# A change to a kernel

A Trainium2 kernel in Tile. Each change is traced through the code before it is run; then its result is given, and at the end why.

## The inputs

From the reference program:

~~~python
D_MODEL = 1024
BATCH = 1
SEQ = 128
DEPTH = 2
DEC_BATCH = 1
DEC_SEQ = 512
PAST_LEN = 128
GRID_W = 64
NORM_EPS = 1e-6
NEG_BIG = -1e30
LB_EPS = 1e-6
A_HEADS = 4
A_DK = 128
A_DV = 128
A_CHUNK = 64
SHORT_CONV = 5
B_HEADS = 4
B_DK = 128
B_DV = 128
B_CHUNK = 32
C_QHEADS = 8
C_KVHEADS = 2
C_GROUP = C_QHEADS // C_KVHEADS
C_HD = 64
C_WINDOW = 128
C_BLOCK = 128
ROPE_THETA = 10000.0
N_BRANCH = 3
BRANCH_W = 512
D_FF = 2816
FFN_CONV = 3
A_QK_W = A_HEADS * A_DK
A_V_W = A_HEADS * A_DV
B_K_W = B_HEADS * B_DK
B_V_W = B_HEADS * B_DV
C_Q_W = C_QHEADS * C_HD
C_KV_W = C_KVHEADS * C_HD
SPLIT_SIZES = (A_QK_W, A_QK_W, A_V_W, A_V_W, 2 * A_HEADS, 2 * A_HEADS,
               B_K_W, B_V_W, 2 * B_K_W, B_V_W,
               C_Q_W, C_KV_W, C_KV_W,
               N_BRANCH * D_MODEL)
SPLIT_POINTS = tuple(np.cumsum(SPLIT_SIZES)[:-1].tolist())
D_IN = int(sum(SPLIT_SIZES))
kernel_name = 'hybrid_diffusion_trunk_step'
~~~

The reference program's inputs, by name, type and shape:

~~~text
x_prompt: float32 [1, 128, 1024]
x_sample: float32 [1, 512, 1024]
state_delta: float32 [1, 2, 2, 4, 128, 128]
state_hgrn: float32 [1, 2, 2, 4, 128, 128]
cache_k: float32 [1, 2, 128, 2, 64]
cache_v: float32 [1, 2, 128, 2, 64]
c: float32 [1, 1024]
c_ctx: float32 [1024]
ada_w: float32 [2, 1024, 6144]
ada_b: float32 [2, 6144]
norm1_w: float32 [2, 1024]
w_in: float32 [2, 1024, 8464]
conv_a: float32 [2, 5, 1536]
a_log: float32 [2, 2, 4]
dt_bias: float32 [2, 2, 4]
norm_a: float32 [2, 128]
lb_logits: float32 [2, 2, 512]
norm_b: float32 [2, 128]
q_norm: float32 [2, 64]
k_norm: float32 [2, 64]
sink: float32 [2, 8]
w_branch: float32 [2, 3, 512, 1024]
w_out: float32 [2, 1024, 1024]
norm2_w: float32 [2, 1024]
w_up: float32 [2, 1024, 5632]
conv_ffn: float32 [2, 3, 5632]
w_down: float32 [2, 2816, 1024]
~~~

## The kernel

This version passes the check below. Parts that the changes do not touch are left out, as marked.

~~~python
from contextlib import ExitStack
import numpy as np
import concourse.bass as bass
import concourse.tile as tile
from concourse import mybir
F32 = mybir.dt.float32
F32R = mybir.dt.float32r
BF16 = mybir.dt.bfloat16
I32 = mybir.dt.int32
AF = mybir.ActivationFunctionType
ALU = mybir.AluOpType
AX = mybir.AxisListType
PSUM = bass.MemoryType.PSUM
D = 1024
KD = 8
L = 2
TS = 512
TP = 128
T = TS + TP
DFF = 2816
NF = DFF // 128
EPS = 1e-6
NEG = -1e30
FF_GROUPS = ((0, 8), (8, 15), (15, 22))
NPAIR = 18
NEXTRA = 8
LEAD = 900.0
MARGIN = 150.0
NORM_MARGIN = 150.0
ENGS = ("pe", "act", "dve", "pool")
HOPS = np.array([[0.0, 197.0, 196.0, 300.0], [281.0, 143.0, 142.0, 300.0], [256.0, 128.0, 127.0, 300.0], [80.0, 80.0, 80.0, 0.0]])
EXTRA = {"delta": 0.0, "delta1": 0.0, "hgrn": 0.0, "attn": 0.0}
TBL = 1280.0
PRIO = {"norm": -1, "delta": 1, "delta1": 1, "ab": 0, "hgrn": 2, "attn": 3, "ada": 4}
C_ROOM = 4
NRAW = 4
NHI = 4
W_AT = 1
W_EARLY = 6
BLK = ((0, 256), (256, T))
SETS = {AF.Sqrt: ("sqrt",), AF.Exp: ("exp", "ln_exp"), AF.Tanh: ("exp", "sigmoid", "silu"), AF.Sigmoid: ("sigmoid",), AF.Silu: ("silu",),
        AF.Ln: ("ln", "ln_exp")}
MIX_ORDER = tuple((x[0], int(x[1])) for x in "a0 a1 b0 a2 b1 a3 b2 b3".split())
C_I, C_ONE, C_MISC, C_UI, C_LI, C_LS, C_US, C_LM, C_PERM, C_SWAP, C_BD, C_CP, C_COS = 0, 1, 2, 3, 4, 5, 6, 7, 14, 15, 16, 17, 19
C_SIN = C_COS + 4
N_CST = (C_SIN + 4) * 128
C_END = C_COS * 128
IN_COL = {"q": 0, "k": 512, "v": 1024, "ga": 1536, "ab": 2048, "qb": 2064, "ib": 2576,
# ... lines 49 to 53 left out
    def put(i, a):
        c[:, i * 128:i * 128 + a.shape[1]] = a
# ... lines 56 to 89 left out
    row, col = (pos // 64).astype(np.float32), (pos % 64).astype(np.float32)
# ... lines 91 to 95 left out
    def __init__(self, name, gen, serial=True):
        self.name, self.gen, self.serial = name, gen, serial
        self.now = 0.0
        self.cond = None
        self.done = False
    def blocked(self):
        if self.cond is not None:
            t = self.cond()
            if t is None:
                return True
            self.now = max(self.now, t)
            self.cond = None
        return False
class Chain:
    def __init__(self, trunk, items):
        self.items, self.stream = list(items), Stream("aux", None)
        self.stream.now = trunk.clk["pe"]
class Slots:
    def __init__(self, tiles):
        self.tiles = tiles
        self.free = [[True, True] for _ in tiles]
    def n_half(self):
        return sum(a + b for a, b in self.free)
    def n_pair(self):
        return sum(a and b for a, b in self.free)
    def half(self):
        for want in (1, 2):
            for i, f in enumerate(self.free):
                if sum(f) == want:
                    j = 0 if f[0] else 1
                    f[j] = False
                    return Half(self, i, j)
        raise RuntimeError("no slot")
    def pair(self):
        for i in range(len(self.free) - 1, -1, -1):
            if all(self.free[i]):
                self.free[i] = [False, False]
                return Pair(self, i)
        raise RuntimeError("no slot pair")
class Half:
    def __init__(self, pool, i, j):
        self.pool, self.i, self.j = pool, i, j
        self.ap = pool.tiles[i][:, j, :]
        self.c4 = self.ap.rearrange("p (c x) -> p c x", c=4)
    def release(self):
        assert not self.pool.free[self.i][self.j]
        self.pool.free[self.i][self.j] = True
class Pair:
    def __init__(self, pool, i):
        self.pool, self.i = pool, i
        self.ap = pool.tiles[i][:]
        self.c4 = self.ap.rearrange("p d (c x) -> p d c x", c=4)
    def release(self):
        assert self.pool.free[self.i] == [False, False]
        self.pool.free[self.i] = [True, True]
class View:
    def __init__(self, pair, j):
        self.ap, self.c4 = pair.ap[:, j], pair.c4[:, j]
def mix(t, m, first):
    (ps, pn), (s1, n1), (s0, n) = t.ap
    sign = -1 if first else 1
    return bass.AP(t.tensor, t.offset + (s1 if first else 0),
                   [[ps, pn], [2 * m * s0, n // (2 * m)], [sign * s1 + m * s0, 2], [s0, m]])
def mix_chunk(v, c, m, width=128):
    nb = width // (2 * m)
    return v[:, c * nb:(c + 1) * nb]
def swapped_factor(t, m, first_plane, first_odd):
    (ps, pn), (s1, n1), (s0, nb) = t.ap
    off = t.offset + (s1 if first_plane else 0) + s0
    step = (-s1 if first_plane else s1) - s0
    return bass.AP(t.tensor, off, [[ps, pn], [2 * s0, nb // 2], [step, 2], [0, m]])
def blocks(a, m):
    return a.rearrange("p (b h m) -> p b h m", h=2, m=m)
def by32(a):
    return a.rearrange("p (c g x) -> p c g x", g=4, x=32)
def bc(ap, axis, n):
    d = [list(x) for x in ap.ap]
    d.insert(axis, [0, n])
    return bass.AP(ap.tensor, ap.offset, d)
class Trunk:
    def __init__(self, ctx, tc, ins, outs):
        self.ctx, self.tc, self.nc = ctx, tc, tc.nc
        self.i, self.o = ins, outs
        self.clk = {"pe": 0.0, "dve": 0.0, "act": 0.0, "pool": 0.0, "sync": 0.0, "dma": 0.0}
        self.aux = []
        self.auxs = Stream("aux", None)
# ... lines 182 to 188 left out
    GRAIN = 32
    def _cells(self, ap):
# ... lines 191 to 202 left out
        if t is None:
            size = 1
            for x in h.shape[1:]:
                size *= x
            t = self.cells[key] = np.full((2 * len(ENGS), size // self.GRAIN + 2), -1e9)
        return t[:, max(lo, 0) // self.GRAIN:(hi - 1) // self.GRAIN + 1]
    def _ready(self, e, outs, ins):
        n = len(ENGS)
        m = np.full(2 * n, -1e9)
        for c in ins:
            np.maximum(m[:n], c[:n].max(axis=1), out=m[:n])
        for c in outs:
            np.maximum(m, c.max(axis=1), out=m)
        return float((np.maximum(m[:n], m[n:]) + HOPS[:, e]).max())
    def _go(self, eng, cost, outs, ins):
        e, n = ENGS.index(eng), len(ENGS)
        oc = [self._cells(a) for a in outs]
        ic = [self._cells(a) for a in ins]
        t = max(self.clk[eng], self._ready(e, oc, ic)) + cost
        self.clk[eng] = t
        for c in oc:
            c[e] = t
        for c in ic:
            np.maximum(c[n + e], t, out=c[n + e])
        s = self.cur
        s.now = max(s.now, t) if s.serial else t
    @staticmethod
    def _psum(ap):
        return ap.tensor.name.startswith(("sd", "mm"))
    @staticmethod
    def _n(ap):
        n = 1
        for x in ap.shape[1:]:
            n *= x
        return n
    def mm(self, out, lhsT, rhs, start=True, stop=True):
        n = self._n(rhs)
        if rhs.dtype == F32:
            c = 2 * max(n / 1.2 + 2, out.shape[0] / 1.2, 27)
        elif rhs.dtype == F32R and n < 256:
            c = max(n / 0.6, 27)
        else:
            c = max(n / 2.4 + 2, 27)
        if out.shape[0] <= 32:
            c = max(c / 4, 27)
        elif out.shape[0] <= 64:
            c = max(c / 2, 27)
        self._go("pe", c, [out], [lhsT, rhs])
        self.nc.tensor.matmul(out, lhsT, rhs, start=start, stop=stop)
    def tr(self, out, in_):
        self._go("pe", max(self._n(in_) / 1.2, 27) + 2, [out], [in_])
        k = in_.shape[0]
        self.nc.tensor.transpose(out, in_, self.c_i[:k, :k])
    def act(self, out, in_, func=AF.Copy, scale=1.0, bias=0.0, accum=None):
        c = 0.833 * self._n(in_) + (52 if self._psum(in_) else 93)
        kw = {}
        ins, outs = [in_], [out]
        if func in SETS and self.table not in SETS[func]:
            c += TBL
            self.table = SETS[func][0]
        if not isinstance(scale, float):
            c += 93
            ins.append(scale)
        if not isinstance(bias, float):
            c += 93
            ins.append(bias)
        if accum is not None:
            kw["accum_out"] = accum
            c += 60
            outs.append(accum)
        self._go("act", c, outs, ins)
        self.nc.scalar.activation(out=out, in_=in_, func=func, scale=scale, bias=bias, **kw)
    def cp(self, out, in_):
        self.act(out, in_, AF.Copy)
    def _dve(self, out, per, *ins):
        self._go("dve", per * self._n(out) + 65, [out], [a for a in ins if isinstance(a, bass.AP)])
    def tt(self, out, a, b, op):
        self._dve(out, 1.04, a, b)
        self.nc.vector.tensor_tensor(out, a, b, op=op)
    def mul(self, out, a, b):
        self.tt(out, a, b, ALU.mult)
    def add(self, out, a, b):
        self.tt(out, a, b, ALU.add)
    def sub(self, out, a, b):
        self.tt(out, a, b, ALU.subtract)
    def stt(self, out, a, s, b, op0, op1):
        self._dve(out, 1.04, a, s, b)
        self.nc.vector.scalar_tensor_tensor(out=out, in0=a, scalar=s, in1=b, op0=op0, op1=op1)
    def ts(self, out, a, s1, op0, s2=None, op1=None):
        self._dve(out, 1.04 if self._psum(a) else 0.52, a, s1, s2)
        if op1 is None:
            self.nc.vector.tensor_scalar(out, a, s1, None, op0=op0)
        else:
            self.nc.vector.tensor_scalar(out, a, s1, s2, op0=op0, op1=op1)
    def vcopy(self, out, in_):
        self._dve(out, 1.04 if self._psum(in_) else 0.52, in_)
        self.nc.vector.tensor_copy(out, in_)
    def vtr(self, out, in_):
        self._dve(out, 1.04, in_)
        self.nc.vector.transpose(out, in_)
    def recip(self, out, in_):
        self._dve(out, 6.5, in_)
        self.nc.vector.reciprocal(out, in_)
    def rmax(self, out, in_):
        self._go("dve", 1.04 * self._n(in_) + 65, [out], [in_])
        self.nc.vector.tensor_reduce(out, in_, axis=AX.X, op=ALU.max)
    def rsum(self, out, in_):
        self._go("dve", 1.04 * self._n(in_) + 65, [out], [in_])
        self.nc.vector.tensor_reduce(out, in_, axis=AX.X, op=ALU.add)
    def pred(self, out, mask, data):
        self._dve(out, 1.04, out, data)
        self.nc.vector.copy_predicated(out, mask, data)
    def dma(self, out, in_, queue="pool"):
        load = self.in_sbuf(out)
        e, n = ENGS.index("pool"), len(ENGS)
        c = self._cells(out if load else in_)
        t = max(self.clk[queue], self._ready(e, [c] if load else [], [] if load else [c])) + (1050.0 if queue == "pool" else 450.0)
        self.clk[queue] = t
        self.clk["dma"] = max(self.clk["dma"], t) + out.shape[0] * self._n(out) / 90.0
        t = self.clk["dma"] + 2000.0
        if load:
            c[e] = t
        else:
            np.maximum(c[n + e], t, out=c[n + e])
        (self.nc.gpsimd if queue == "pool" else self.nc.sync).dma_start(out=out, in_=in_)
        return t
    @staticmethod
    def in_sbuf(ap):
        return type(ap.tensor).__name__ != "DRamTensorHandle"
    def rsqrt_ops(self, out, x, t):
        ops = [lambda: self.ts(t.bitcast(I32), x.bitcast(I32), 1, ALU.logical_shift_right),
               lambda: self.ts(out.bitcast(I32), t.bitcast(I32), -1, ALU.mult, 0x5f3759df, ALU.add)]
        return ops + [lambda: self.mul(t, out, out),
                      lambda: self.stt(t, t, -0.5, x, ALU.mult, ALU.mult),
                      lambda: self.stt(out, t, 1.5, out, ALU.add, ALU.mult)] * 3
    def rsqrt(self, out, x, t):
        for op in self.rsqrt_ops(out, x, t):
            op()
    def psd(self):
        return self.rotating(self.sd, [128, 512], "sd", 4)
    def rotating(self, pool, shape, name, n_buf, dtype=F32, **kw):
        t = pool.tile(shape, dtype, name=name, **kw)
        n = self.rot[name] = self.rot.get(name, -1) + 1
        self.alias[t[:].tensor.name] = (name, n % n_buf)
        return t
    def chain(self, items):
        c = Chain(self, items)
        self.aux.append(c)
        return c
    def next_aux(self):
        best = None
        for c in self.aux:
            t = max(c.stream.now + 130.0, self.clk[c.items[0][0]])
            if best is None or t < best[0]:
                best = t, c
        return best
    def pump(self):
        while self.aux:
            t, c = self.next_aux()
            if t > self.clk["pe"] + LEAD:
                return
            self.run_aux(c)
    def run_aux(self, c):
        prev, self.cur = self.cur, c.stream
        c.items.pop(0)[1]()
        self.cur = prev
        if not c.items:
            self.aux.remove(c)
    def drain(self, *chains):
        while left := [c for c in (chains or self.aux) if c.items]:
            t, c = min(((max(c.stream.now + 130.0, self.clk[c.items[0][0]]), i, c) for i, c in enumerate(left)))[0::2]
            self.run_aux(c)
    def step(self, s):
        self.cur = s
        s.now = max(s.now, 0.0)
        try:
            c = next(s.gen)
        except StopIteration:
            s.done = True
            return
        s.now += EXTRA.get(s.name, 0.0)
        if c is not None:
            s.cond = c
    def drive(self):
        while not self.main.done:
# ... lines 388 to 390 left out
            if go:
                self.step(min(go, key=lambda s: (PRIO.get(s.name, 0), s.now)))
            elif not self.main.blocked():
                self.step(self.main)
            elif ready:
                s = min(ready, key=lambda s: s.now)
                self.clk["pe"] = max(self.clk["pe"], s.now)
                self.step(s)
# ... lines 399 to 403 left out
    def spawn(self, name, gen):
        s = Stream(name, gen)
        s.now = self.clk["pe"]
        self.sides.append(s)
        return s
    def half(self, *pools):
        for p in pools:
            if p.n_half():
                return p.half()
        raise RuntimeError("no slot")
    def pair(self, *pools):
        for p in pools:
            if p.n_pair():
                return p.pair()
        raise RuntimeError("no slot pair")
    def room(self, pairs, halves, *pools):
        def ok():
            np_ = sum(p.n_pair() for p in pools)
            return 0.0 if np_ >= pairs and sum(p.n_half() for p in pools) - 2 * pairs >= halves else None
        return ok
    def wait(self, *evs):
        return lambda: max(self.ev[e] for e in evs) if all(e in self.ev for e in evs) else None
    def post(self, ev):
        self.ev[ev] = self.cur.now if self.cur.serial else max(self.clk["act"], self.clk["dve"])
    def setup(self):
        tc, nc, ctx = self.tc, self.nc, self.ctx
        pool = lambda name, bufs=1, **kw: ctx.enter_context(tc.tile_pool(name=name, bufs=bufs, **kw))
        self.const = pool("const")
        self.hp = pool("h")
        self.wp = pool("w")
        self.mmp = pool("mmp", 2, space=PSUM)
        self.sd = pool("sdp", 4, space=PSUM)
        self.cst = self.const.tile([128, C_END], F32, name="cst")
        C = lambda i, n=1: self.cst[:, i * 128:(i + n) * 128]
        self.C = C
# ... lines 439 to 442 left out
        self.hh = self.hp.tile([128, KD, T], F32R, name="hh")
        self.hl = self.hp.tile([128, KD, T], F32R, name="hl")
        self.S = [self.const.tile([128, 648], F32, name=f"S{j}") for j in range(2)]
        self.Cv = [self.const.tile([128, 648], F32, name=f"Cv{j}") for j in range(4)]
        self.xspill = nc.dram_tensor("xspill", (128, KD, T), F32, kind="Internal").ap()
        self.pspill = nc.dram_tensor("pspill", (7, 128, 4, 128), F32, kind="Internal").ap()
        self.V = self.const.tile([128, 560], F32, name="V")
        self.mod = [self.const.tile([128, 48, 2], F32, name=f"mod{l}") for l in range(L)]
        self.a1 = [self.const.tile([128, KD, 2], F32, name=f"a1_{l}") for l in range(L)]
        self.a2 = [self.const.tile([128, KD, 2], F32, name=f"a2_{l}") for l in range(L)]
        self.bcv = self.const.tile([128, 176], F32, name="bcv")
        self.cT = self.const.tile([128, KD, 38], F32, name="cT")
        self.lb = self.const.tile([128, 2, 8], F32, name="lb")
        self.ident16 = self.const.tile([128, 128], BF16, name="ident16")
        self.mneg = self.const.tile([128, 2, 128], BF16, name="mneg")
        self.r5 = self.const.tile([128, 17], F32, name="r5")
        self.c_eps = self.r5[:, 15:16]
        nc.vector.memset(self.c_eps, EPS)
    def params(self, init):
        I = self.i
# ... lines 463 to 478 left out
        for gi, g in enumerate((g0, g1, g2, g3, g4, g5)):
            n = sum(x[2] for x in g)
            t = init.tile([128, 128], F32, name=f"prm{gi}")
# ... lines 482 to 492 left out
        bcr = self.bcr = init.tile([1, 176], F32, name="bcr")
# ... lines 494 to 497 left out
    def params_in(self, gi):
        t, n, col = self.prm[gi]
        ps = self.psd()
        self.tr(ps[:, :n], t[:n, :])
        self.cp(self.V[:, col:col + n], ps[:, :n])
    def params_rest(self, init):
# ... lines 504 to 516 left out
        e = init.tile([128, 2, 2, 4], F32, name="lbe")
        mx = init.tile([128, 2, 4], F32, name="lbm")
# ... lines 519 to 529 left out
    def zero_pads(self, S):
        self.nc.vector.memset(S[:, 0:2], 0.0)
        self.nc.vector.memset(S[:, 514:516], 0.0)
        self.nc.vector.memset(S[:, 644:646], 0.0)
    def cond_setup(self):
        self.nc.vector.memset(self.cT, 0.0)
        cond = self.V[:, 0:16].rearrange("p (c k) -> p k c", c=2)
        self.act(self.cT[:, :, 6:8], cond, AF.Silu)
    def load_x(self, xin, x, t):
        for q in range(2):
            ps = self.psd()
            for j in range(4):
                k = q * 4 + j
                self.tr(ps[:, j * 128:(j + 1) * 128], xin[t][:, k * 128:(k + 1) * 128])
            o = x[:, q * 4:q * 4 + 4, t * 128:(t + 1) * 128]
            i = ps.rearrange("p (j t) -> p j t", j=4)
            if q:
                self.cp(o, i)
            else:
                self.vcopy(o, i)
    def ada(self, l, chunks, raws, arows, gap=0.0, group=2):
        issued = 0
        at = []
        def issue():
            nonlocal issued
            if issued < len(chunks):
                j = chunks[issued]
                for g in range(4):
                    t = self.dma(raws[issued % len(raws)][g],
                                 self.i["ada_w"][l, g * 256:(g + 1) * 256, j * 256:(j + 1) * 256].rearrange("(k p) c -> p k c", p=128),
                                 "pool" if gap else "sync")
                at.append(t)
                issued += 1
        for _ in raws:
# ... lines 564 to 597 left out
    def ada_tiles(self, pool, sets):
        raws = [[pool.tile([128, 2, 256], F32, name=f"ar{i}_{g}") for g in range(4)] for i in range(sets)]
        return raws, [pool.tile([128, 256], F32, name=f"arows{i}") for i in range(2)]
    def wspecs(self):
        I = self.i
        out = []
        def w_in(l, c0, n=128):
            out.append((("in", l, c0), I["w_in"][l, :, c0:c0 + n], 8, n))
# ... lines 606 to 624 left out
        def a(h):
            o.extend(("in", IN_COL[n] + h * 128, 128) for n in "qkv")
            if h == 0:
                o.insert(2, ("in", IN_COL["ab"], 16))
        def b(h):
            o.extend(("in", IN_COL[n] + h * 128, 128) for n in ("qb", "ib", "ff", "fb"))
# ... lines 631 to 662 left out
    def w_issue(self):
        while self.w_dma < min(len(self.units), len(self.w_done) + NRAW):
            u = self.w_order[self.w_dma]
            key, h, src, kt, n, _ = self.units[u]
            raw = self.rotating(self.wp, [128, 4, 128], "wraw", NRAW, bufs=NRAW)
            if n < 128:
                self.nc.gpsimd.memset(raw[:, :kt, n:32], 0.0)
            self.dma(raw[:, :kt, :n], src[:128 * kt].rearrange("(k p) c -> p k c", p=128), "sync")
            self.w_rawt[u] = raw
            self.w_dma += 1
# ... lines 673 to 676 left out
        key, _, _, kt, n, own = self.units[u]
# ... lines 678 to 689 left out
        def go():
            raw = self.w_rawt.pop(u)
            if n < 128:
                self.cp(hi[:, :kt, :n].bitcast(F32), raw[:, :kt, :n])
            else:
                self.cp(hi[:, :kt, :n], raw[:, :kt, :n])
                self.sub(lo[:, :kt, :n], raw[:, :kt, :n], hi[:, :kt, :n].bitcast(F32))
            self.w_done.add(u)
# ... lines 698 to 700 left out
    def w_tick(self):
        while self.w_queue():
            pass
        if self.w_pend:
            prev, self.cur = self.cur, self.auxs
            self.w_pend.pop(0)()
            self.cur = prev
        self.w_issue()
    def w_take(self, key, h):
        u = self.w_use
        assert self.units[u][:2] == (key, h), (self.units[u][:2], key, h)
        while u not in self.w_done:
            self.w_tick()
        self.w_use += 1
        return self.w_hl.pop(u)
    def k_steps(self, ps, w, ah, al, k, kt, bs=(0, 1)):
        hi, lo = w
        for first, wt, av in ((True, hi, ah), (False, hi, al), (False, lo, ah)):
            for b in bs:
                c0, c1 = BLK[b]
                self.mm(ps[:, b, :c1 - c0], wt[:, k % 4, :], av[:, k, c0:c1], start=(k == 0 and first), stop=(k == kt - 1 and wt is lo))
    def mtile(self, key, ah, al, kt):
        ps = self.rotating(self.mmp, [128, 2, 512], "mm", 2)
        for k in range(kt):
            if k % 4 == 0:
                w = self.w_take(key, k // 4)
            self.k_steps(ps, w, ah, al, k, kt)
            if k % 4 == 3 or k == kt - 1:
                self.w_free += 1
            if k % 4 == W_AT or (k % 4 == 3 and self.w_pend):
                self.w_tick()
            yield None
        self.ps = ps
# ... lines 734 to 766 left out
    def s_view(a):
        return a[:, :, 0:256]
    @staticmethod
    def p_view(a):
        return a[:, 1, 256:384]
    @staticmethod
    def s2(a):
        return a.rearrange("p (a b) -> p a b", a=2)
    @staticmethod
    def ranges(b):
        return ((0, 256, 0),) if b == 0 else ((256, TS, 0), (TS, T, 1))
    def post_x(self, x, d, b):
        c0, c1 = BLK[b]
        s = self.N[0][:, c0:c1]
        if d == 0:
            self.act(s, x[:, d, c0:c1], AF.Square)
        else:
            sq = self.N[1 + d % 2][:, c0:c1]
            self.act(sq, x[:, d, c0:c1], AF.Square)
            if d < KD - 1:
                self.add(s, s, sq)
# ... lines 788 to 815 left out
        def scaled(k):
            for b in bs:
                t = self.N[1 + k % 2]
                for lo, hi, j in self.ranges(b):
                    self.stt(t[:, lo:hi], x[:, k, lo:hi], a[:, k, j:j + 1], self.N[0][:, lo:hi], ALU.mult, ALU.mult)
                    self.act(self.hh[:, k, lo:hi], t[:, lo:hi], AF.Identity, bias=sh[:, k, j:j + 1])
        def low(k):
            for b in bs:
                t = self.N[1 + k % 2]
                for lo, hi, j in self.ranges(b):
                    self.stt(self.hl[:, k, lo:hi], t[:, lo:hi], sh[:, k, j:j + 1], self.hh[:, k, lo:hi].bitcast(F32),
                             ALU.add, ALU.subtract)
                self.post((tag, k, b))
# ... lines 829 to 838 left out
    def first_tiles(self, keys, tag, by_row=False):
# ... lines 840 to 854 left out
        self.first = pss
    def conv(self, S, out, width, cols):
        o0 = 2 - width // 2
        n = 642
        def tap(j):
            def go():
                w = self.V[:, cols[j]:cols[j] + 1]
                src = S[:, o0 + j:o0 + j + n]
                if j == 0:
                    self.ts(out[:, :n], src, w, ALU.mult)
                else:
                    self.stt(out[:, :n], src, w, out[:, :n], ALU.mult, ALU.add)
            return "dve", go
        return [tap(j) for j in range(width)]
    def to_src(self, S, ps):
        self.cp(self.s2(S[:, 2:514]), self.s_view(ps))
        self.cp(S[:, 516:644], self.p_view(ps))
    def alpha_beta(self, l, ps):
# ... lines 873 to 877 left out
        yield None
        pt = self.psd()
        for t in range(5):
            self.mm(pt[:, t * 16:(t + 1) * 16], raw[:, t * 128:(t + 1) * 128], self.c_sum)
        pair.release()
        ab = sc["ab"]
        pv = pt[:, :80].rearrange("p (t j) -> p t j", t=5)
        for d in range(2):
            for half in range(2):
                o = ab[:, half, d]
                j0 = half * 8 + d * 4
                self.vcopy(o[:, 0:4, :], pv[:, 0:4, j0:j0 + 4].rearrange("p t h -> p h t"))
                self.vcopy(o[:, 4, :], pv[:, 4, j0:j0 + 4])
        self.act(sc["beta"], ab[:, 0], AF.Sigmoid)
        yield None
        al = ab[:, 1]
        for d in range(2):
            b = self.bcv[:, 16 + l * 8 + d * 4:16 + l * 8 + d * 4 + 4]
            self.add(al[:, d, 0:4, :], al[:, d, 0:4, :], bc(b, 2, 4))
            self.add(al[:, d, 4, :], al[:, d, 4, :], b)
        t0, t1, t2 = sc["t0"], sc["t1"], sc["t2"]
# ... lines 899 to 901 left out
        yield None
        self.act(t0, t0, AF.Exp, scale=-1.0)
        yield None
        self.ts(t1, t0, 1.0, ALU.add)
# ... lines 906 to 923 left out
        for d in range(2):
            b = self.bcv[:, l * 8 + d * 4:l * 8 + d * 4 + 4]
            self.stt(g[:, d, 0:4, :], t2[:, d, 0:4, :], -1.0, bc(b, 2, 4), ALU.mult, ALU.mult)
            self.stt(g[:, d, 4, :], t2[:, d, 4, :], -1.0, b, ALU.mult, ALU.mult)
        yield None
# ... lines 929 to 941 left out
    def delta(self, l, w, batches):
# ... lines 943 to 945 left out
        sl = (self.extra, self.slots)
        P, X, XT, kd = (self.pair(*sl) for _ in range(4))
        att, xs, vh = (self.half(*sl) for _ in range(3))
        ath, ph = View(P, 0), View(P, 1)
        attf, attb = View(kd, 0), View(kd, 1)
        yield self.wait(("scal", l))
        E = sc["ex"]
        for b in batches:
            if b == 4:
                yield self.wait(*[("A", l, h) for h in range(4)])
                yield self.room(0, 3, *sl)
                self.ain[4] = tuple(self.half(*sl) for _ in range(3))
                self.cur.now = max(self.from_spill(j, h.c4) for j, h in enumerate(self.ain[4]))
                yield None
# ... lines 960 to 970 left out
            for c in range(4):
                self.tr(pk[:, c * 128:(c + 1) * 128], k.c4[:, c])
            for c in range(4):
                self.tr(pq[:, c * 128:(c + 1) * 128], q.c4[:, c])
            for c in range(4):
                self.act(xs.c4[:, c], pk[:, c * 128:(c + 1) * 128], AF.Square, accum=ssk[:, c:c + 1])
            for c in range(4):
                self.act(xs.c4[:, c], pq[:, c * 128:(c + 1) * 128], AF.Square, accum=ssq[:, c:c + 1])
            self.mul(kd.c4, bc(pk.rearrange("p (c x) -> p c x", c=4), 1, 2), bc(es, 3, 128))
            nk = sc["nk"]
            rk = sc["rk"]
# ... lines 982 to 985 left out
            b0 = sc["b0"]
            self.mul(b0, beta, bc(ssk, 1, 2))
            self.ts(sc["cq"], ssq, EPS, ALU.add, 128.0 * EPS, ALU.mult)
            yield None
            pv = self.psd()
            for c in range(4):
                self.tr(pv[:, c * 128:(c + 1) * 128], v.c4[:, c])
            self.mul(vh.c4, pv.rearrange("p (c x) -> p c x", c=4), bc(nk, 2, 128))
            v.release()
            gl = X
            self.mul(gl.c4, bc(self.C(C_LS, 2).rearrange("p (d x) -> p d x", d=2), 2, 4), bc(g, 3, 128))
            yield None
            pd = self.psd()
            for c in range(4):
                o = pd[:, c * 128:(c + 1) * 128]
                self.mm(o, gl.c4[:, 0, c], self.c_ui, True, False)
                self.mm(o, gl.c4[:, 1, c], self.c_li, False, True)
            self.act(ph.ap, pd, AF.Exp)
            yield None
            pkk, pqk = self.psd(), self.psd()
            for c in range(4):
                self.mm(pkk[:, c * 128:(c + 1) * 128], k.c4[:, c], k.c4[:, c])
            for c in range(4):
                self.mm(pqk[:, c * 128:(c + 1) * 128], k.c4[:, c], q.c4[:, c])
            self.mul(ath.ap, pkk, ph.ap)
            self.mul(att.ap, pqk, ph.ap)
            small, phc = X.ap[:, 0, 0:128], ph.ap[:, 0:128]
            XC, XTC = (xs.ap[:, o:o + 256].rearrange("p (d n) -> p d n", d=2) for o in (0, 256))
            c32 = XC.rearrange("p d (c x) -> p d c x", c=4)
            self.mul(c32, bc(bc(self.C(C_CP)[:, 0:32], 1, 4), 1, 2), bc(b0, 3, 32))
            self.cp(XTC, XC)
            yield None
            for i in range(5):
                m = 1 << i
                pp = self.psd()[:, 0:128]
                e = mix(XC, m, 0)
                yt = mix(XTC, m, 1)
                for c in range(4):
                    for g in range(4):
                        r = slice(32 * g, 32 * g + 32)
                        self.mm(pp[r, c * 32:(c + 1) * 32], ath.c4[r, c, r], mix_chunk(e, c, m, 32)[r])
                self.mul(phc.rearrange("p (c x) -> p c x", c=4), pp.rearrange("p (c x) -> p c x", c=4),
                         bc(self.C(C_CP, 2)[:, 32 * i + 32:32 * i + 64], 1, 4))
                yield None
                px = self.psd()[:, 0:128]
                for c in range(4):
                    for g in range(4):
                        r = slice(32 * g, 32 * g + 32)
                        self.mm(px[r, c * 32:(c + 1) * 32], phc[r, c * 32:(c + 1) * 32], mix_chunk(yt, c, m, 32)[r])
                self.vtr(small, px)
                self.sub(yt, yt, blocks(px, m))
                self.sub(e, e, blocks(small, m))
                yield None
            for full, part in ((X, XC), (XT, XTC)):
                for d in range(2):
                    self.mul(by32(full.ap[:, d]), bc(part[:, d].rearrange("p (c x) -> p c x", c=4), 2, 4),
                             bc(by32(self.C(C_BD))[:, 0], 1, 4))
                yield None
            for i in (5, 6):
                m = 1 << i
                pp = self.psd()
                e = mix(X.ap, m, 0)
                yt = mix(XT.ap, m, 1)
                for c in range(4):
                    self.mm(pp[:, c * 128:(c + 1) * 128], ath.c4[:, c], mix_chunk(e, c, m))
                self.mul(ph.c4, pp.rearrange("p (c x) -> p c x", c=4), bc(self.C(C_LM + i), 1, 4))
                yield None
                px = self.psd()
                for c in range(4):
                    self.mm(px[:, c * 128:(c + 1) * 128], ph.c4[:, c], mix_chunk(yt, c, m))
                if i < 6:
                    self.cp(xs.ap, px)
                    self.sub(yt, yt, blocks(xs.ap, m))
                    yield None
                    pt = self.psd()
                    for c in range(4):
                        self.tr(pt[:, c * 128:(c + 1) * 128], xs.c4[:, c])
                    self.sub(e, e, blocks(pt, m))
                else:
                    self.sub(yt, yt, blocks(px, m))
                yield None
            vn = X
            if b < 4:
                state = lambda d, c: st0[:, d] if c == 3 * d else St.c4[:, d, c]
                for s in range(4):
                    cf, cb = s, 3 - s
                    cs = (cf, cb)
                    pz = self.psd()
                    for d in range(2):
                        self.mm(pz[:, d * 128:(d + 1) * 128], k.c4[:, cs[d]], state(d, cs[d]))
                    zz = (xs.c4[:, 0], xs.c4[:, 1])
                    for d in range(2):
                        self.stt(zz[d], pz[:, d * 128:(d + 1) * 128], neg[:, d, cs[d]:cs[d] + 1], vh.c4[:, cs[d]],
                                 ALU.mult, ALU.add)
                    yield None
                    pn = self.psd()
                    for d in range(2):
                        self.mm(pn[:, d * 128:(d + 1) * 128], XT.c4[:, d, cs[d]], zz[d])
                    (ps_, pn_), (s1, _), (s2, _), (s0, _) = vn.c4.ap
                    vo = bass.AP(vn.c4.tensor, vn.c4.offset + cf * s2, [[ps_, pn_], [s1 + (cb - cf) * s2, 2], [s0, 128]])
                    self.cp(vo, pn[:, 0:256].rearrange("p (d x) -> p d x", d=2))
                    yield None
                    if s < 3:
                        pu = self.psd()
                        for d in range(2):
                            self.mm(pu[:, d * 128:(d + 1) * 128], kd.c4[:, d, cs[d]], vn.c4[:, d, cs[d]])
                        for d in range(2):
                            nx = cs[d] + (1 if d == 0 else -1)
                            self.stt(St.c4[:, d, nx], state(d, cs[d]), el[:, d, cs[d]:cs[d] + 1],
                                     pu[:, d * 128:(d + 1) * 128], ALU.mult, ALU.add)
                        yield None
                self.mul(attf.c4, att.c4, bc(self.c_ui, 1, 4))
                self.mul(attb.c4, att.c4, bc(self.c_li, 1, 4))
                pas = []
                for d in range(2):
# ... lines 1101 to 1104 left out
                for c in range(4):
                    self.act(xs.c4[:, c], pas[0][:, c * 128:(c + 1) * 128], AF.Copy, scale=eg[:, 0, c:c + 1])
                for c in range(4):
                    self.stt(xs.c4[:, c], pas[1][:, c * 128:(c + 1) * 128], eg[:, 1, c:c + 1], xs.c4[:, c], ALU.mult, ALU.add)
                yield None
                po = self.psd()
                for c in range(4):
                    o = po[:, c * 128:(c + 1) * 128]
                    self.mm(o, attf.c4[:, c], vn.c4[:, 0, c], True, False)
                    self.mm(o, attb.c4[:, c], vn.c4[:, 1, c], False, True)
                self.add(xs.ap, xs.ap, po)
                yield None
            else:
                for d in range(2):
                    pn = self.psd()
                    for c in range(4):
                        self.mm(pn[:, c * 128:(c + 1) * 128], XT.c4[:, d, c], vh.c4[:, c])
                    self.cp(vn.ap[:, d], pn)
                yield None
                for d in range(2):
# ... lines 1125 to 1128 left out
                    self.dma(self.o[2][0, l, d].rearrange("h k v -> k h v"), St.c4[:, d])
                self.mul(attf.c4, att.c4, bc(self.c_ui, 1, 4))
                self.mul(attb.c4, att.c4, bc(self.c_li, 1, 4))
                yield None
                po = self.psd()
                for c in range(4):
                    o = po[:, c * 128:(c + 1) * 128]
                    self.mm(o, attf.c4[:, c], vn.c4[:, 0, c], True, False)
                    self.mm(o, attb.c4[:, c], vn.c4[:, 1, c], False, True)
                self.cp(xs.ap, po)
                yield None
            q.release()
            k.release()
            if not self.slots.n_half():
                yield self.room(0, 1, self.slots)
            self.oa[b] = self.slots.half()
            yield from self.finish_tokens(xs, View(XT, 0), sc["cq"], self.oa[b], sc["ss"])
            self.post(("oa", l, b))
        for h in (att, xs, vh, P, X, XT, kd):
            h.release()
        self.post(("D", l, w))
    def finish_tokens(self, src, tmp, cq, dst, ss):
# ... lines 1151 to 1156 left out
        self.rsqrt(ss[:, 1], ss[:, 0], ss[:, 2])
        self.mul(src.c4, src.c4, bc(ss[:, 1], 2, 128))
        yield None
        pt = self.psd()
        for c in range(4):
            self.tr(pt[:, c * 128:(c + 1) * 128], src.c4[:, c])
        self.cp(dst.ap, pt)
        yield None
    def hgrn(self, l):
        sc, nc, sl = self.sc, self.nc, self.slots
        yield self.room(3, 5, sl)
        f, k, Q = (sl.pair() for _ in range(3))
        att, kst, f2, f4, vh = (sl.half() for _ in range(5))
        kd, St, st0 = f, k, self.st0[2]
        for b in range(5):
            if b == 4:
                yield self.wait(*[("B", l, h) for h in range(4)])
                yield self.room(1, 2, sl)
                zp = sl.pair()
                self.bin[4] = (sl.half(), sl.half(), zp)
                parts = (self.bin[4][0].c4, self.bin[4][1].c4, zp.c4[:, 0], zp.c4[:, 1])
                self.cur.now = max([self.from_spill(3 + j, parts[j]) for j in (2, 3, 1, 0)][:2])
# ... lines 1179 to 1185 left out
            self.act(f.ap, z.ap, AF.Sigmoid)
            self.act(k.ap, z.ap, AF.Sigmoid, scale=-1.0)
            z.release()
            if l > 0:
                for d in range(2):
                    for c in range(4):
                        if b < 4 and c:
                            continue
                        h = b if b < 4 else c
                        sl_ = (slice(None), d) if b < 4 else (slice(None), d, slice(c * 128, c * 128 + 128))
                        lb = self.lb[:, 0, d * 4 + h:d * 4 + h + 1]
                        om = self.lb[:, 1, d * 4 + h:d * 4 + h + 1]
# ... lines 1198 to 1200 left out
            for c in range(4):
                self.tr(pv[:, c * 128:(c + 1) * 128], i_.c4[:, c])
            self.cp(vh.ap, pv)
            i_.release()
# ... lines 1205 to 1215 left out
            F = f.ap
            fbuf = [f2.ap, f4.ap[:, 0:256], f4.ap[:, 256:384], f4.ap[:, 384:448], f4.ap[:, 448:480], f4.ap[:, 480:496],
                    f4.ap[:, 496:504]]
            for i in range(7):
# ... lines 1220 to 1250 left out
                F = Fn
# ... lines 1252 to 1295 left out
    def attention(self, l):
        sc, nc = self.sc, self.nc
        sl = (self.slots,)
        I = self.i
        yield self.room(3, 5, *sl)
        ppair = self.pair(*sl)
        PT = [self.pair(*sl) for _ in range(2)]
# ... lines 1303 to 1356 left out
        def rope(a):
            pr = self.psd()
            self.mm(pr, self.C(C_PERM), a)
            self.mul(Pf[0], pr, c_sin)
            self.mul(a, a, c_cos)
            self.add(a, a, Pf[0])
# ... lines 1363 to 1375 left out
        self.act(self.qcp.ap, self.qcp.ap, AF.Copy, scale=wq)
        sums = PT[1].c4[:, 1]
# ... lines 1378 to 1400 left out
        half = lambda e: slice(64 * e, 64 * e + 64)
# ... lines 1402 to 1475 left out
    def prompt_stage(self):
        return self.rotating(self.mp, [128, 128], "pst", 2, bufs=2)
    def to_spill(self, j, h, st):
        self.dma(self.pspill[j, :, h, :], st)
    def from_spill(self, j, a):
        return self.dma(a, self.pspill[j])
    def mixer(self, l, x):
# ... lines 1483 to 1488 left out
        mp = self.m_pool.enter_context(self.tc.tile_pool(name=f"mix{l}", bufs=1))
        self.slots = Slots([mp.tile([128, 2, 512], F32, name=f"sl{i}") for i in range(NPAIR)])
        self.mp = mp
        self.st0 = [mp.tile([128, 2, 128], F32, name=f"st0{i}") for i in range(3)]
        sc = self.sc = {}
        for name, shape in (("ab", [2, 2, 5, 4]), ("beta", [2, 5, 4]), ("g", [2, 5, 4]), ("t0", [2, 5, 4]), ("t1", [2, 5, 4]),
# ... lines 1495 to 1498 left out
            sc[name] = mp.tile([128] + shape, F32, name="sc_" + name)
        m1 = ExitStack()
        ep = m1.enter_context(self.tc.tile_pool(name=f"extra{l}", bufs=1))
        sl = self.slots
        ex = self.extra = Slots([ep.tile([128, 2, 512], F32, name=f"ex{i}") for i in range(NEXTRA)])
# ... lines 1504 to 1518 left out
            def fin():
                self.act(self.ain[h][j].ap, cv[:, 0:512], AF.Silu)
            def fin_p():
                self.act(cv[:, 514:642], cv[:, 514:642], AF.Silu)
                self.to_spill(j, h, cv[:, 514:642])
                done[h] = done.get(h, 0) + 1
                if done[h] == 3:
                    self.post(("A", l, h))
# ... lines 1527 to 1589 left out
        def attn_out():
            yield self.wait(("C", l))
            for j in range(4):
                for a, lo, hi in ((self.qc[j // 2].ap[:, j % 2], 0, 512), (self.qcp.c4[:, j], 512, 640)):
                    self.cp(self.ohh[:, j, lo:hi], a)
                    self.sub(self.ohl[:, j, lo:hi], a, self.ohh[:, j, lo:hi].bitcast(F32))
            for h in (*self.qc, self.qcp):
                h.release()
# ... lines 1598 to 1601 left out
            def to_h(d):
                for a, lo, hi in ((merged[d].ap, 0, 512), (merged["p", d // 4].c4[:, d % 4], 512, 640)):
                    self.act(self.hh[:, d, lo:hi], a, AF.Copy, scale=0.5)
                    self.stt(self.hl[:, d, lo:hi], a, 0.5, self.hh[:, d, lo:hi].bitcast(F32), ALU.mult, ALU.subtract)
# ... lines 1606 to 1638 left out
        op = m2.enter_context(self.tc.tile_pool(name=f"out{l}", bufs=1))
        self.ohh = op.tile([128, 4, T], F32R, name="ohh")
        self.ohl = op.tile([128, 4, T], F32R, name="ohl")
# ... lines 1642 to 1651 left out
    def open_f(self, l, first=False):
        self.x_pool = ExitStack()
        fp = self.fp = self.x_pool.enter_context(self.tc.tile_pool(name=f"ffn{l}", bufs=1))
        x = fp.tile([128, KD, T], F32, name="x")
        self.N = [fp.tile([128, T], F32, name=f"N{j}") for j in range(3)]
# ... lines 1657 to 1659 left out
        self.wx = fp.tile([128, 4, 2, 4, 128], F32R, name="wx")
        self.S2 = self.S + [fp.tile([128, 648], F32, name=f"S{j}") for j in range(2)]
        for S in self.S2[2:]:
            self.zero_pads(S)
        self.fh = fp.tile([128, 8, T], F32R, name="fh")
        self.fl = fp.tile([128, 8, T], F32R, name="fl")
        return x
    def x_update(self, x, d, ps, gate, b):
        c0 = BLK[b][0]
        for lo, hi, j in self.ranges(b):
            self.stt(x[:, d, lo:hi], ps[:, b, lo - c0:hi - c0], gate[:, d, j:j + 1], x[:, d, lo:hi], ALU.mult, ALU.add)
    def ffn(self, l, x):
# ... lines 1672 to 1689 left out
        for gi, (g0, g1) in enumerate(FF_GROUPS):
# ... lines 1691 to 1707 left out
                    def fin(a=self.Cv[(n - 2) % 4], b=cv, c=chains[-1]):
                        self.drain(c) if c.items else None
                        self.mul(b[:, 0:642], a[:, 0:642], b[:, 0:642])
                    def hi(s0, lo, hi, b=cv, j=f - g0):
                        return "act", lambda: self.cp(self.fh[:, j, lo:hi], b[:, s0:s0 + hi - lo])
                    def low(s0, lo, hi, b=cv, j=f - g0):
                        return "dve", lambda: self.sub(self.fl[:, j, lo:hi], b[:, s0:s0 + hi - lo], self.fh[:, j, lo:hi].bitcast(F32))
# ... lines 1715 to 1717 left out
            if last and l + 1 == L:
                self.y_pool = ExitStack()
                self.ybuf = self.y_pool.enter_context(self.tc.tile_pool(name="yb", bufs=1)).tile([128, 5, D], F32, name="y")
# ... lines 1721 to 1738 left out
    def write_y(self, x, d):
        for t in range(5):
            ps = self.psd()
            self.tr(ps[:, 0:128], x[:, d, t * 128:(t + 1) * 128])
            (self.cp if t % 2 else self.vcopy)(self.ybuf[:, t, d * 128:(d + 1) * 128], ps[:, 0:128])
            if d % 4 == 3:
                c = slice((d - 3) * 128, (d + 1) * 128)
                dst = self.o[1][0, t * 128:(t + 1) * 128, c] if t < 4 else self.o[0][0, :, c]
                self.nc.sync.dma_start(out=dst, in_=self.ybuf[:, t, c])
    def program(self):
        init_stack = ExitStack()
        x = self.open_f("i", True)
        init = init_stack.enter_context(self.tc.tile_pool(name="init", bufs=1))
# ... lines 1752 to 1755 left out
        for t in range(5):
            xin.append(init.tile([128, D], F32, name=f"xin{t}"))
# ... lines 1758 to 1786 left out
    def run(self):
        self.setup()
        self.w_init()
        self.main = Stream("main", self.program(), serial=False)
        self.drive()
        for s in self.sides:
            assert s.done, s.name
_INS = ["x_prompt", "x_sample", "state_delta", "state_hgrn", "cache_k", "cache_v", "c", "c_ctx", "ada_w", "ada_b",
        "norm1_w", "w_in", "conv_a", "a_log", "dt_bias", "norm_a", "lb_logits", "norm_b", "q_norm", "k_norm", "sink",
        "w_branch", "w_out", "norm2_w", "w_up", "conv_ffn", "w_down"]
_OUTS = [(1, 128, 1024), (1, 512, 1024), (1, 2, 2, 4, 128, 128), (1, 2, 2, 4, 128, 128), (1, 2, 128, 2, 64), (1, 2, 128, 2, 64)]
def build(tc, ins, outs):
    with ExitStack() as ctx:
        with tc.manual_schedule():
            Trunk(ctx, tc, ins, outs).run()
def kernel(**inputs):
# ... lines 1803 to 1806 left out
    for name in _INS:
        a = np.ascontiguousarray(inputs[name])
        arrays[f"in_{name}_dram"] = a
        ins[name] = nc.dram_tensor(f"in_{name}_dram", a.shape, mybir.dt.from_np(a.dtype), kind="ExternalInput").ap()
    arrays["in_cst_dram"] = shape_constants()
    ins["cst"] = nc.dram_tensor("in_cst_dram", arrays["in_cst_dram"].shape, F32, kind="ExternalInput").ap()
    for i, shape in enumerate(_OUTS):
        outs.append(nc.dram_tensor(f"out_{i}_dram", shape, F32, kind="ExternalOutput").ap())
# ... lines 1815 to 1819 left out
~~~

## The check

Each version is built for the chip and then run in the instruction-level simulator with its race detector on. The run must end, and the outputs must be finite and agree with the reference within bounds. A version can fail by a data race, a semaphore race, a deadlock, NaN or inf, wrong values, a read of memory that it has not written, or a refusal by the build. The simulator fills memory that was never written with NaN and refuses most reads of bytes that still belong to an earlier tile. Tile gives a tile its slot at its first write; tiles of one tag take their slots in the order in which the code first writes them, while other ready work may be reordered; a deadlock over slots is found when the kernel is built.

## Change 1, to the kernel above

~~~diff
--- before.py
+++ after.py
@@ -300,6 +300,9 @@
     def vtr(self, out, in_):
         self._dve(out, 1.04, in_)
         self.nc.vector.transpose(out, in_)
+    def zero(self, out):
+        self._go("pool", 0.9 * self._n(out) + 100, [out], [])
+        self.nc.gpsimd.memset(out, 0.0)
     def recip(self, out, in_):
         self._dve(out, 6.5, in_)
         self.nc.vector.reciprocal(out, in_)
@@ -1010,6 +1013,9 @@
             self.mul(ath.ap, pkk, ph.ap)
             self.mul(att.ap, pqk, ph.ap)
             small, phc = X.ap[:, 0, 0:128], ph.ap[:, 0:128]
+            x64 = X.ap[:, 1, 0:256].rearrange("p (c x) -> p c x", c=4)
+            self.zero(XT.ap)
+            self.zero(x64)
             XC, XTC = (xs.ap[:, o:o + 256].rearrange("p (d n) -> p d n", d=2) for o in (0, 256))
             c32 = XC.rearrange("p d (c x) -> p d c x", c=4)
             self.mul(c32, bc(bc(self.C(C_CP)[:, 0:32], 1, 4), 1, 2), bc(b0, 3, 32))
@@ -1036,34 +1042,51 @@
                 self.sub(yt, yt, blocks(px, m))
                 self.sub(e, e, blocks(small, m))
                 yield None
-            for full, part in ((X, XC), (XT, XTC)):
+            rows = [slice(32 * g, 32 * g + 32) for g in range(4)]
+            cols = lambda t, c: t[:, c * 32:(c + 1) * 32]
+            pp = self.psd()[:, 0:128]
+            for c in range(4):
+                for g in range(4):
+                    self.mm(cols(pp, c)[rows[g ^ 1]], ath.c4[rows[g], c, rows[g ^ 1]], cols(XC[:, g % 2], c)[rows[g]])
+            self.cp(phc, pp)
+            for g in range(4):
+                self.vcopy(XT.c4[rows[g], :, :, rows[g]], XTC[rows[g]].rearrange("p d (c x) -> p d c x", c=4))
+            for g in range(4):
+                o = 32 * (g % 2)
+                self.vcopy(x64[rows[g], :, o:o + 32], XC[rows[g], g // 2].rearrange("p (c x) -> p c x", c=4))
+            yield None
+            px = self.psd()
+            pxt, pxx = px[:, 0:128], px[:, 128:256]
+            for c in range(4):
+                for g in range(4):
+                    r = rows[g ^ 1]
+                    self.mm(cols(pxt, c)[rows[g]], cols(phc, c)[r], cols(XTC[:, g % 2], c)[r])
+            for c in range(4):
+                for g in (0, 3):
+                    r = rows[g ^ 1]
+                    self.mm(cols(pxx, c)[r], cols(XTC[:, g % 2], c)[r], cols(phc, c)[r])
+            for g in (1, 2):
+                o = 32 * (1 - g % 2)
+                self.act(x64[rows[g], :, o:o + 32], pxx[rows[g]].rearrange("p (c x) -> p c x", c=4), AF.Copy, scale=-1.0)
+            for g in range(4):
+                self.act(XT.c4[rows[g], g % 2, :, rows[g ^ 1]], pxt[rows[g]].rearrange("p (c x) -> p c x", c=4), AF.Copy, scale=-1.0)
+            yield None
+            half = (slice(0, 64), slice(64, 128))
+            ph64 = ph.ap[:, 128:384].rearrange("p (c x) -> p c x", c=4)
+            pp = self.psd()[:, 0:256].rearrange("p (c x) -> p c x", c=4)
+            for c in range(4):
                 for d in range(2):
-                    self.mul(by32(full.ap[:, d]), bc(part[:, d].rearrange("p (c x) -> p c x", c=4), 2, 4),
-                             bc(by32(self.C(C_BD))[:, 0], 1, 4))
-                yield None
-            for i in (5, 6):
-                m = 1 << i
-                pp = self.psd()
-                e = mix(X.ap, m, 0)
-                yt = mix(XT.ap, m, 1)
-                for c in range(4):
-                    self.mm(pp[:, c * 128:(c + 1) * 128], ath.c4[:, c], mix_chunk(e, c, m))
-                self.mul(ph.c4, pp.rearrange("p (c x) -> p c x", c=4), bc(self.C(C_LM + i), 1, 4))
-                yield None
-                px = self.psd()
-                for c in range(4):
-                    self.mm(px[:, c * 128:(c + 1) * 128], ph.c4[:, c], mix_chunk(yt, c, m))
-                if i < 6:
-                    self.cp(xs.ap, px)
-                    self.sub(yt, yt, blocks(xs.ap, m))
-                    yield None
-                    pt = self.psd()
-                    for c in range(4):
-                        self.tr(pt[:, c * 128:(c + 1) * 128], xs.c4[:, c])
-                    self.sub(e, e, blocks(pt, m))
-                else:
-                    self.sub(yt, yt, blocks(px, m))
-                yield None
+                    self.mm(pp[half[1 - d], c], ath.c4[half[d], c, half[1 - d]], x64[half[d], c])
+            self.cp(ph64, pp)
+            yield None
+            px = self.psd()[:, 0:256].rearrange("p (c x) -> p c x", c=4)
+            for c in range(4):
+                for d in range(2):
+                    r = half[1 - d]
+                    self.mm(px[half[d], c], ph64[r, c], XT.c4[r, d, c, r])
+            for d in range(2):
+                self.act(XT.c4[half[d], d, :, half[1 - d]], px[half[d]], AF.Copy, scale=-1.0)
+            yield None
             vn = X
             if b < 4:
                 state = lambda d, c: st0[:, d] if c == 3 * d else St.c4[:, d, c]
~~~

### Trace

1. The hunks, in order.
- Hunk 1 adds `zero`: a GpSimd `memset(out, 0.0)`, booked on the "pool" clock.
- Hunk 2, inside the batch loop of `delta`: new view `x64 = X.ap[:, 1, 0:256]` as [128, 4, 64]; `zero(XT.ap)` ([128, 2, 512]) and `zero(x64)`.
- Hunk 3 removes the `C_BD` expansion and the `i in (5, 6)` levels, which used full 128-partition matmuls. It adds 32×32 matmuls into `pp`, `pxt` and `pxx`, then 64×64 matmuls into `pp` and `px`. Each `psd()` is one [128, 512] fp32 tile of pool "sdp" (4 bufs), one bank. SBUF written: `phc`, `ph64`, `x64`, `XT`.

2. The memsets. `X` and `XT` are SBUF slot tiles, so GpSimd may write them. Does `zero(x64)` destroy live data? `gl = X` is last read by `self.mm(o, gl.c4[:, 1, c], self.c_li, False, True)`, which is traced earlier, and Tile orders the overwrite behind it. `XT` was last used in the previous batch, as `XT.c4[:, d, cs[d]]` and as the `View(XT, 0)` scratch of `finish_tokens`; both come earlier in trace order. `small` is `X.ap[:, 0, 0:128]`, plane 0, disjoint from `x64` in plane 1. The two memsets are GpSimd neighbours on different tiles and read nothing.

3. Tile positions in the kept loop, as a baseline. `self.mm(pp[r, c*32:(c+1)*32], ath.c4[r, c, r], ...[r])` has operands at partition 32g and output at partition 32g, so the tile is (32g, 32g). Four row tiles write one bank, but quadrant g is only ever written by row tile g.

4. First new group, `cols(pp, c)[rows[g ^ 1]]` from operands at `rows[g]`.
- c=0: g=0 has row tile 0 and output partitions 32–63; g=1 row 32, output 0–31; g=2 row 64, output 96–127; g=3 row 96, output 64–95. All write columns 0–31.
- c=3 repeats this map at columns 96–127.
- Does one quadrant receive two row tiles? No: quadrant q is always written from row tile q^1. The exposure at bank level is that of step 3, and at quadrant level it is clean.
- All of `pp[:, 0:128]` is written before `self.cp(phc, pp)`.
- Every matmul has start and stop set and none accumulates, so cleared bits do no harm.

5. The copies. `vcopy(XT.c4[rows[g], :, :, rows[g]], XTC[rows[g]]...)` has shape [32, 2, 4, 32] on both sides, one input, the same start partition. `x64[rows[g], :, o:o+32]` takes `XC[rows[g], g // 2]`: g=0 plane 0 at o=0; g=1 plane 0 at o=32; g=2 plane 1 at o=0; g=3 plane 1 at o=32. Shapes are [32, 4, 32]. `XC` and `XTC` are fully written by `mul(c32, ...)` and `cp(XTC, XC)`.

6. Second group, one tile `px = self.psd()`, with `pxt = px[:, 0:128]` and `pxx = px[:, 128:256]`: one bank.
- `pxt`: operands at `r = rows[g ^ 1]`, output at `rows[g]`. Quadrant 0 comes from row tile 32, quadrant 1 from row 0, quadrant 2 from row 96, quadrant 3 from row 64.
- `pxx`, g=0: r = rows[1], operands at 32, output quadrant 1, tile (32, 32). g=3: r = rows[2], tile (64, 64), output quadrant 2.
- Quadrant 1 of this bank is therefore written by row tile 0 (`pxt`, g=1) and by row tile 32 (`pxx`, g=0). Quadrant 2 is written by row tile 96 (`pxt`, g=2) and by row tile 64 (`pxx`, g=3).

7. Are those pairs ordered? The TensorE issue order at the seam:
- pxt c=3, g=0: row 32, quadrant 0.
- pxt c=3, g=1: row 0, quadrant 1, columns 96–127.
- pxt c=3, g=2: row 96, quadrant 2.
- pxt c=3, g=3: row 64, quadrant 3.
- pxx c=0, g=0: row 32, quadrant 1, columns 128–159.
- pxx c=0, g=3: row 64, quadrant 2.

No `yield`, no other engine's instruction and no new input lies between them. `pxx` reads `XTC` and `phc`, which `pxt` already waited for, and the column ranges are disjoint, so no data dependency forces a wait. The Trainium skill, "TensorE: Matmul & The Clock Gate", says matmuls start and end in program order, but those in distinct row groups run concurrently, a few nanoseconds apart. Program order therefore does not keep them out of the bank together. The Trainium skill, "PSUM — Partial Sum Buffer", says different row tiles must be synchronised by software on one bank, and that two such writes of one tiling mode into one bank × quadrant raise the collision error at four or more fp32 columns per matmul; these have 32. Tile gives two TensorE instructions queue order only. The pair (row 0, row 32) on quadrant 1 is three instructions apart, and the pair (row 96, row 64) on quadrant 2 also three. This is an unordered PSUM bank conflict, present in every batch and independent of the schedule. The kept loop of step 3 never builds it, since `pp` and `px` are separate tiles with a fixed row tile per quadrant.

8. The evacuations. The `for g in (1, 2)` copies read `pxx[rows[1]]` and `pxx[rows[2]]`, exactly the quadrants written by g=0 and g=3, all four c. Quadrants 0 and 3 of `pxx` stay unwritten and unread. For g=1, o=0, rows 32–63 get columns 0–31; for g=2, o=32, rows 64–95 get columns 32–63. The remaining blocks of `x64` hold the memset's zero. `XT.c4[rows[g], g % 2, :, rows[g ^ 1]]` reads `pxt`, fully written. All these readers are ScalarE, so no second reading engine meets them on the bank.

9. The 64 level. `pp[half[1-d], c]` from operands at `half[d]`: partitions 64–127 always come from row tile 0, partitions 0–63 from row tile 64. `px[half[d], c]` from `r = half[1-d]` has the same fixed map in its own tile. `ph64 = ph.ap[:, 128:384]` is disjoint from `phc` and written whole by `cp(ph64, pp)` before use. `XT.c4[r, d, c, r]`: d=0 reads rows 64–127 of plane 0, which has its off-diagonal block at g=2 (rows 64–95, columns 96–127); d=1 reads rows 0–63 of plane 1, with its block at g=1. Plane 0 is consistently upper and plane 1 lower, with zeros from the memset elsewhere. The masks in `shape_constants` are left out, so the algebra is checked for pattern only.

10. The removed block. It made three `psd()` calls at i=5 and two at i=6; the new code makes four and adds no pool. Full `X` is no longer formed, and `vn = X` is written chunk by chunk before it is read. `by32` and `C_BD` merely lose a use.

11. Weighing. Every new read has a writer and the operands are legal for their engines. The one fault is in step 7: `pxt` and `pxx` share a bank, and quadrants 1 and 2 take unsynchronised writes from two row tiles. It is met in the first batch of `delta`, before any output. The remaining doubt is whether the builder refuses it first or the detector accepts queue order. The forecast is a PSUM bank conflict reported as a race.

Verdict before the run: it fails with a data race (chance of passing: 30 in 100).

### Result

The version failed with a data race.

~~~text
PsumBankConflict: PSUM bank conflict (core 0): PE WRITE(sd_1907) and the earlier PE WRITE(sd_1907) both use PSUM bank 5, partitions 32-63, and nothing orders them: the earlier instruction is PE instruction #1027 and engine PE is only synchronized with PE instructions through #985. PSUM collision: two Tensor Engine matmuls from different row tiles (stationary operands at SBUF partitions 0 and 32, tiling mode 32x32) write the same PSUM bank quadrant (partitions 32-63 and 32-63) without ordering. The PE array runs different row tiles of one tiling mode concurrently; on trn2 this is NRT error 1004 (PSUM_COLLISION) at 4 or more fp32 columns per matmul and silently wrong sums at 1-2 columns.
Prior Instruction I-1921 :  PE Matmult out=[dt.float32@sd_1907_set+16480:[[512, 32], [1, 32]]] in=[dt.float32@ex0_743_set+992:[[1024, 32], [1, 32]], dt.float32@ex7_750_set+608:[[1024, 32], [1, 32]]] start_tensor_calc=True stop_tensor_calc=True tile_size=(32, 32) tile_position=(0, 32) 
Current Instruction I-1924 :  PE Matmult out=[dt.float32@sd_1907_set+16512:[[512, 32], [1, 32]]] in=[dt.float32@ex7_750_set+33280:[[1024, 32], [1, 32]], dt.float32@ex0_743_set+33536:[[1024, 32], [1, 32]]] start_tensor_calc=True stop_tensor_calc=True tile_size=(32, 32) tile_position=(32, 32) 
~~~

## Trying a fix

Step 7 found this: I-1921, tile (0, 32), is `pxt` at column 96; I-1924, tile (32, 32), is `pxx` at column 128. Both write `sd_1907`, bank 5, partitions 32-63. A separate `psd()` tile for `pxx` supplies separate banks and fixes each quadrant's row tile.

~~~diff
--- before.py
+++ after.py
@@ -1056,6 +1056,5 @@
                 self.vcopy(x64[rows[g], :, o:o + 32], XC[rows[g], g // 2].rearrange("p (c x) -> p c x", c=4))
             yield None
-            px = self.psd()
-            pxt, pxx = px[:, 0:128], px[:, 128:256]
+            pxt, pxx = self.psd()[:, 0:128], self.psd()[:, 0:128]
             for c in range(4):
                 for g in range(4):
~~~

Two live tiles never share a bank, so quadrants 1 and 2 of each tile now see one row tile only. The other new groups already have that fixed map. The extra tile shifts the use of the four "sd" buffers, but `pkk` and `pqk` already hold two at once without a `yield` between, so a slot deadlock is unlikely. What remains is wrong values that the conflict hid; the block indices match the removed levels, though the masks are not printed. Chance of passing: 86 in 100.

The patched version passed the check.

The run confirms that separate tiles for `pxt` and `pxx` end the conflict and that the outputs agree with the reference in the simulator; the patched version was not run on a chip. The patch cures the fault: it orders nothing further between the two groups and keeps the whole change. It gives up one more "sd" tile per batch, five `psd()` calls where step 10 counted four.

## Why change 1 failed

The rule that decides the case is the message's, and it agrees with the Trainium skill, "PSUM — Partial Sum Buffer": different row tiles of one tiling mode writing one bank × quadrant need software ordering, disjoint columns or not.

Before the change, the kept `for i in range(5)` loop also put four row tiles in one bank, but quadrant g received only row tile g.

A chip can meet this fault whenever the two writes overlap in time: that page reports error 1004 at four or more fp32 columns, and these matmuls write 32 (not run on a chip).

The trace in hindsight. Steps 6 and 7 decided it, and they hold.

The doubt of step 11 is settled: the build accepted the kernel and the detector did not accept queue order. The second pair, on quadrant 2, was not reported, since it comes one matmul later; the patched version lacks it. Step 9 rested on the left-out `shape_constants` and checked pattern only; the patched version, which differs only in this allocation, agreed with the reference in the simulator.

To carry over. When matmuls that use only some rows of the array write one PSUM bank, list for each output quadrant the operands' start partition in every group. Two different row tiles of one tiling mode on one bank × quadrant can collide even at disjoint columns, unless a wait or an explicit drain orders the second write after the first has finished; queue order is not enough.
